# A change to a kernel

A Trainium2 kernel in Tile. Each change is traced through the code before it is run; then its result is given, and at the end why.

## The inputs

From the reference program:

~~~python
D_MODEL = 1024
BATCH = 1
SEQ = 1024
DEPTH = 1
GRID_W = 64
CTX_LEN = 256
D_BRANCH = D_MODEL // 2
NA_HEAD_DIM = 64
NA_HEADS = D_BRANCH // NA_HEAD_DIM
WIN_ROWS = 8
WIN_COLS = 16
Q_COLS = 16
BAND_COLS = min(Q_COLS + WIN_COLS, GRID_W)
SHORT_CONV_W = 3
CONF_CONV_W = 31
N_BRANCH = 3
EPS = 1e-6
NEG_INF = -1e30
A_Q = 0 * D_BRANCH
A_K = 1 * D_BRANCH
A_V = 2 * D_BRANCH
A_Z = 3 * D_BRANCH
B_B = 4 * D_BRANCH
B_C = 5 * D_BRANCH
B_V = 6 * D_BRANCH
B_Z = 7 * D_BRANCH
C_GLU = 8 * D_BRANCH
C_Z = 10 * D_BRANCH
GATES = 11 * D_BRANCH
D_IN = GATES + N_BRANCH * D_MODEL
kernel_name = 'hybrid_na_shortconv_conformer_dit'
_drawn_inputs = setup_inputs
def setup_inputs(seed: int = 0) -> dict:
    key = jax.random.key(seed)
    ks = jax.random.split(key, 20)
    def nrm(k, shape, scale):
        return jax.random.normal(k, shape, jnp.float32) * scale
    return {
        'x': nrm(ks[0], (BATCH, SEQ, D_MODEL), 1.0),
        'c': nrm(ks[1], (BATCH, D_MODEL), 1.0),
        'ctx': nrm(ks[2], (BATCH, CTX_LEN, D_MODEL), 1.0),
        'c_ctx': nrm(ks[3], (D_MODEL,), 1.0),
        'norm_g': 1.0 + nrm(ks[4], (DEPTH, D_MODEL), 0.05),
        'w_ada': nrm(ks[5], (DEPTH, D_MODEL, 3 * D_MODEL), D_MODEL ** -0.5),
        'b_ada': nrm(ks[6], (DEPTH, 3 * D_MODEL), 0.02),
        'w_in': nrm(ks[7], (DEPTH, D_MODEL, D_IN), D_MODEL ** -0.5),
        'q_norm_g': 1.0 + nrm(ks[8], (DEPTH, NA_HEAD_DIM), 0.05),
        'k_norm_g': 1.0 + nrm(ks[9], (DEPTH, NA_HEAD_DIM), 0.05),
        'rpb': nrm(ks[10], (DEPTH, NA_HEADS, 2 * WIN_ROWS - 1, 2 * WIN_COLS - 1), 0.1),
        'conv_short_w': nrm(ks[11], (DEPTH, SHORT_CONV_W, D_BRANCH), SHORT_CONV_W ** -0.5),
        'conv_conf_w': nrm(ks[12], (DEPTH, CONF_CONV_W, D_BRANCH), CONF_CONV_W ** -0.5),
        'conv_conf_b': nrm(ks[13], (DEPTH, D_BRANCH), 0.02),
        'ln_conf_g': 1.0 + nrm(ks[14], (DEPTH, D_BRANCH), 0.05),
        'ln_conf_b': nrm(ks[15], (DEPTH, D_BRANCH), 0.02),
        'w_out_a': nrm(ks[16], (DEPTH, D_BRANCH, D_MODEL), D_BRANCH ** -0.5),
        'w_out_b': nrm(ks[17], (DEPTH, D_BRANCH, D_MODEL), D_BRANCH ** -0.5),
        'w_out_c': nrm(ks[18], (DEPTH, D_BRANCH, D_MODEL), D_BRANCH ** -0.5),
        'w_o': nrm(ks[19], (DEPTH, D_MODEL, D_MODEL), D_MODEL ** -0.5),
    }
def setup_inputs(seed=0):
    import zlib
    import numpy as np
    out = dict(_drawn_inputs(seed))
    spreads = {}
    factors = {'ctx': 3.369,
     'q_norm_g': 8.0,
     'k_norm_g': 8.0,
     'rpb': 49.503,
     'conv_conf_b': 8.0,
     'ln_conf_g': 7.172,
     'ln_conf_b': 27.228}
    for name, (base, spread) in spreads.items():
        noise = np.random.default_rng([zlib.crc32(name.encode()), seed]).standard_normal(out[name].shape)
        drawn = base * np.exp(spread * noise) if base else spread * noise
        out[name] = __import__('jax').numpy.asarray(drawn.astype(out[name].dtype))
    for name, factor in factors.items():
        out[name] = (out[name] * factor).astype(out[name].dtype)
    return out
~~~

## The kernel

This version passes the check below. Parts that the changes do not touch are left out, as marked.

~~~python
from contextlib import ExitStack
import concourse.bass as bass
import concourse.tile as tile
from concourse import mybir
from concourse._compat import with_exitstack
from concourse.masks import make_identity
F32 = mybir.dt.float32
F32R = mybir.dt.float32r
BF16 = mybir.dt.bfloat16
AF = mybir.ActivationFunctionType
ALU = mybir.AluOpType
AX = mybir.AxisListType
PSUM = bass.MemoryType.PSUM
DRAM = bass.MemoryType.DRAM
P = 128
D = 1024
KT = 8
S = 1024
L = 256
EPS = 1e-6
HD = 64
IMG_W = 48
TYPE_OFF = (0, 288, 672)
MASK_N = 960
MASK_PAD = 1024
WARM = 10
NT = 2
ROWS = 14
LAG = 3
EARLY = 6
RAW1 = 6
CTX_AT = (8, 3, 3, 3)
LO_POOL, LO_POOL2, W_POOL = (7,), (4, 5, 6, 7), (0, 1, 2, 4, 5, 6)
CTX_ROWS = {0: 1, 1: 2, 2: 3, 3: 4, 4: 5, 5: 6, 6: 7, 7: 7}
@with_exitstack
def tile_hybrid(ctx: ExitStack, tc, x, xT, cx, cond, crow, ng, w_ada, b_ada, wqkv, wz,
# ... lines 37 to 39 left out
    cst = ctx.enter_context(tc.tile_pool(name="cst", bufs=1))
    hctx = ExitStack()
    hp_pool = hctx.enter_context(tc.tile_pool(name="hT", bufs=1))
    edge = ctx.enter_context(tc.tile_pool(name="edge", bufs=1, side="right"))
    edge.tile([P, 32], F32, name="edge")
    rp = ctx.enter_context(tc.tile_pool(name="rp", bufs=6, side="right"))
    wctx = ExitStack()
    wp = wctx.enter_context(tc.tile_pool(name="w", bufs=9, side="right"))
    dram = ctx.enter_context(tc.tile_pool(name="dram", bufs=1, space=DRAM))
    mctx = ExitStack()
    ps_m = mctx.enter_context(tc.tile_pool(name="ps_m", bufs=2, space=PSUM))
    ps_q = mctx.enter_context(tc.tile_pool(name="ps_q", bufs=1, space=PSUM))
    cst.tile([P, 56], F32, name="pad0")
    ident = cst.tile([P, P], F32, name="ident")
    make_identity(nc, ident)
    ones = cst.tile([P, P], F32, name="ones")
    pool.memset(ones, 1.0)
    half_neg = cst.tile([P, 8], F32, name="half_neg")
    pool.memset(half_neg, -0.5)
    def const(src, shape, name):
        t = cst.tile(shape, F32, name=name)
        nc.sync.dma_start(t, src)
        return t
    def rsqrt_mean(dst, ss, n, k):
        pool.tensor_scalar(out=dst, in0=ss, scalar1=1.0 / n, scalar2=EPS, op0=ALU.mult, op1=ALU.add)
        pool.tensor_tensor(out=dst, in0=dst, in1=half_neg[:, :k], op=ALU.pow)
    def split_chunk(src, n, lo_eng, raw=None):
        wp = state["wp"]
        if raw is None:
            raw = wp.tile([P, 384], F32, tag="wr", name="wr", bufs=3)
            nc.sync.dma_start(raw[:, :n], src)
        hi = wp.tile([P, 384], F32R, tag="wh", name="wh")
        act.copy(hi[:, :n], raw[:, :n])
        lo = wp.tile([P, 384], F32R, tag="wl", name="wl")
        state["lo"] = lo_eng.tensor_tensor(out=lo[:, :n], in0=raw[:, :n], in1=hi[:, :n].bitcast(F32), op=ALU.subtract)
        return hi, lo
    def load_w(src, kts, lo_eng):
        parts = []
        for k0 in range(0, kts, 3):
            n = min(3, kts - k0)
            hi, lo = split_chunk(src[:, k0 * P : (k0 + n) * P], n * P, lo_eng)
            for i in range(n):
                parts.append((hi[:, i * P : (i + 1) * P], lo[:, i * P : (i + 1) * P]))
        return parts
    def mm3(ps, terms):
        n = len(terms)
        for i, (ah, al, bh, bl) in enumerate(terms):
            pe.matmul(ps, ah, bh, start=i == 0, stop=False)
            pe.matmul(ps, ah, bl, start=False, stop=False)
            pe.matmul(ps, al, bh, start=False, stop=i == n - 1)
    def qkv_weights(hp):
        return [split_chunk(wqkv[hp, :, k * 384 : (k + 1) * 384], 384, (dve, pool)[k % 2]) for k in range(KT)]
    vd = [dram.tile([S, P], F32, name=f"vd{i}") for i in range(4)]
    yad = [dram.tile([P, S], F32, name=f"yad{i}") for i in range(4)]
    ud = [dram.tile([P, S], F32, name=f"ud{i}") for i in range(4)]
    zad = [dram.tile([P, S], F32, name=f"zad{i}") for i in range(4)]
    zbd = [dram.tile([P, S], F32, name=f"zbd{i}") for i in range(4)]
    ysd = [[[dram.tile([P, S], F32, name=f"ysd{n}{i}{h}") for h in range(2)] for i in range(4)] for n in range(2)]
    zcd = [dram.tile([P, S], F32, name=f"zcd{i}") for i in range(4)]
    cvd = [dram.tile([P, S], F32, name=f"cvd{i}") for i in range(4)]
    gd = [dram.tile([P, S], F32, name=f"gd{i}") for i in range(3 * KT)]
    td = [[dram.tile([P, 512], F32, name=f"td{i}{j}") for j in range(4)] for i in range(4)]
    ZA, BG, CG, BV, BZ, CA, CGL, CZ, GT = 0, 4, 8, 12, 16, 20, 24, 28, 32
    B512 = [slice(0, 512), slice(512, 1024)]
    state = {"wp": wp}
    qg8 = cst.tile([P, 1], F32, name="qg8")
    kgn = cst.tile([P, 1], F32, name="kgn")
    def qkv(hp, w=None, cts=None, first=(), psc=None, mid=None):
        w = w or qkv_weights(hp)
        qT = a1.tile([P, S], F32, tag="qT", name="qT")
        kT = a1.tile([P, 8, P], F32, tag="kT", name="kT")
        kcT = a1.tile([P, L], F32, tag="kcT", name="kcT")
        tms = []
        def image(ts):
            for t in ts:
# ... lines 115 to 117 left out
                else:
                    ps = ps_m.tile([P, 512], F32, tag="m", name="ps")
                    mm3(ps[:, :384], [(hcols(0, k, sl), hcols(1, k, sl), w[k][0], w[k][1]) for k in range(KT)])
                tm = a1.tile([P, 256], F32, tag="tm", name="tm", bufs=5)
                raw = a1.tile([P, 384], F32, tag="raw", name="raw", bufs=3)
# ... lines 123 to 126 left out
                if t % 4 == 3:
                    hf = t // 4
                    ps = ps_q.tile([P, 512], F32, tag="q", name="psq")
# ... lines 130 to 133 left out
                    ps = ps_q.tile([P, 512], F32, tag="q", name="psk")
# ... lines 135 to 139 left out
        def values():
            vb = a1.tile([P, 8, P], F32, tag="vb", name="vb")
            vsrc = vd[hp].rearrange("(r j c) d -> j r c d", r=16, j=8, c=8)
            for j in range(8):
                nc.sync.dma_start(vb[:, j, :], vsrc[j])
            return vb
        def context():
            if not state["vc"]:
                a1.tile([P, 2 * L], F32R, tag="cht", name="cht", bufs=4)
            state["vc"] = 1
            vc = [a1.tile([P, 2, P], F32R, tag=f"vc{h}", name="vc") for h in range(2)]
            pc = psc or [ps_m.tile([P, 512], F32, tag="m", name="psc"), ps_q.tile([P, 512], F32, tag="q", name="psc")]
            for k in range(KT):
                if cts:
                    cht = cts[k // 2][:, k % 2]
                else:
                    cht = a1.tile([P, 2 * L], F32R, tag="cht", name="cht", bufs=4)
# ... lines 157 to 164 left out
            pst_ = ps_q.tile([P, 512], F32, tag="q", name="pskc")
            for t in range(2):
                tm = a1.tile([P, 256], F32, tag="tm", name="tmc", bufs=5)
                raw = a1.tile([P, 384], F32, tag="raw", name="rawc", bufs=3)
# ... lines 169 to 188 left out
        state[hp] = (qT, kT, kcT, vb, vc)
    def norm(ps, dst, n):
        sq = a1.tile([P, 256], F32, tag="sqh", name="sqh", bufs=1)
        act.activation(sq[:, : n * HD], ps, AF.Square)
        ss = cst.tile([P, 4], F32, tag="ssh", name="ssh", bufs=3)
        dve.tensor_reduce(out=ss[:, :n], in_=sq[:, : n * HD].rearrange("p (h d) -> p h d", d=HD), axis=AX.X, op=ALU.add)
        rsqrt_mean(ss[:, :n], ss[:, :n], HD, n)
        dve.tensor_tensor(out=dst.rearrange("p (h d) -> p h d", d=HD), in0=ps.rearrange("p (h d) -> p h d", d=HD),
                          in1=ss[:, :n].rearrange("p (h o) -> p h o", o=1).broadcast_to([P, n, HD]), op=ALU.mult)
    hlf = [[hp_pool.tile([P, 2, 512], F32R, name=f"ha{k}") for k in range(KT)]]
    def hcols(part, k, sl):
        o = sl.start // 512
        return hlf[o][k][:, part, sl.start - o * 512 : sl.stop - o * 512]
    chd = dram.tile([KT, P, 2 * L], F32, name="chd")
    def tmp(name="tmp"):
        return rp.tile([P, 512], F32, tag="tmp", name=name)
    a1ctx = ExitStack()
    a1 = a1ctx.enter_context(tc.tile_pool(name="a1", bufs=1))
    A_t = cst.tile([P, KT, 2], F32, name="A_t")
    state["vc"] = 0
    B_t = cst.tile([P, KT, 2], F32, name="B_t")
    def glu(i, load=None):
        for _ in glu_steps(i, load):
            pass
    def glu_steps(i, load=None):
# ... lines 214 to 216 left out
        for b in range(2):
            ps = ps_m.tile([P, 512], F32, tag="m", name="gps")
# ... lines 219 to 224 left out
        for b in range(2):
            ps = ps_m.tile([P, 512], F32, tag="m", name="aps")
# ... lines 227 to 229 left out
    with tc.tile_pool(name="st", bufs=1) as st, tc.tile_pool(name="ps_t", bufs=1, space=PSUM) as pst:
        zr = rp.tile([P, 512], F32R, tag="tmp", name="zr")
        dve.tensor_copy(zr, half_neg[:, 0:1].broadcast_to([P, 512]))
        warm = pst.tile([P, 512], F32, tag="t", name="warm", bufs=NT)
        for i in range(WARM):
            pe.matmul(warm, zr[:, :P], zr, start=True, stop=True)
        def row4k(name, dt=F32):
            return st.tile([P, D], dt, tag="row", name=name, bufs=ROWS)
        def four(t):
            return t.rearrange("p (a b n) -> p a b n", a=2, b=2)
        def two(t):
            return t.rearrange("p (a n) -> p a n", a=2)
        cond_t = const(cond, [P, KT, 2], "cond_t")
        sig = cst.tile([P, KT, 2], F32, name="sig")
        act.activation(sig, cond_t, AF.Sigmoid)
        dve.tensor_tensor(out=cond_t, in0=cond_t, in1=sig, op=ALU.mult)
        def silu_rows(i):
            r = row4k("sc1") if i else st.tile([P, D], F32, name="sc")
            for h in range(2):
                ps = pst.tile([P, 512], F32, tag="t", name="c_ps", bufs=NT)
                for k in range(4):
                    pe.transpose(out=ps[:, k * P : k * P + P], in_=cond_t[:, 4 * h + k, i : i + 1].broadcast_to([P, P]), identity=ident)
                if i:
                    act.copy(r[:, B512[h]], ps)
                else:
                    dve.tensor_copy(r[:, B512[h]], ps)
            return four(r)
        def load_w_ada(k):
            ws = []
            for j in (1, 0):
                w = four(hp_pool.tile([P, D], F32, tag=f"hb{7 - 2 * k - j}", name="wada") if 2 * k + j < EARLY else row4k("wada"))
                nc.sync.dma_start(w, four(w_ada[j, k]))
                ws.append(w)
            return ws
        def load_x(src, t, x_):
            nc.sync.dma_start(x_, four(src[t * P : (t + 1) * P, :]))
            return x_
        def normed(xt, eng=dve):
            sq = st.tile([P, 2, 2, 256], BF16, tag="sq", name="sq")
            ss = st.tile([P, 1], F32, tag="ss", name="ss", bufs=2)
            act.activation(sq, xt, AF.Square, accum_out=ss)
            rs = st.tile([P, 1], F32, tag="rs", name="rs", bufs=2)
            rsqrt_mean(rs, ss, D, 1)
            eng.tensor_scalar(out=xt, in0=xt, scalar1=rs, scalar2=None, op0=ALU.mult)
            return xt
        def modulated(k, tiles, i, hi, lo, on=act, sub=dve):
            n = len(tiles) * P
            pt = pst.tile([P, 512], F32, tag="t", name="xT_ps", bufs=NT)
# ... lines 278 to 281 left out
            xh = st.tile([P, 512], F32, tag="xh", name="xh", bufs=3)
# ... lines 283 to 290 left out
        b1 = cst.tile([P, KT], F32, name="b1")
        pool.tensor_scalar(out=b1, in0=b_t[:, 8:16], scalar1=1.0, scalar2=None, op0=ALU.add)
        x0 = [load_x(x, t, four(a1.tile([P, D], F32, tag=("qT", "kT", "vb")[t], name="xt")) if t < 3 else four(row4k("xt"))) for t in range(4)]
        wa = [load_w_ada(0)]
        scx = silu_rows(1)
        first = [ps_m.tile([P, 512], F32, tag="m", name="ps") for t in range(2)]
        first += [pst.tile([P, 512], F32, tag="k", name="ps", bufs=3) for t in range(3)]
        first.append(ps_q.tile([P, 512], F32, tag="q", name="ps"))
        dx = st.tile([P, KT, 2], F32, name="dx")
        w0 = []
        def image_ada(k):
            junk = st.tile([P, 2, 2, 256], BF16, tag="junk", name="junk", bufs=1)
            da = st.tile([P, 2], F32, tag="da", name="da", bufs=2)
            for j in range(2):
                dve.scalar_tensor_tensor(out=junk, in0=wa[k][j], scalar=1.0, in1=sc, op0=ALU.mult, op1=ALU.mult,
                                         accum_out=da[:, j : j + 1])
            dve.tensor_scalar(out=A_t[:, k, 0:1], in0=da[:, 0:1], scalar1=b1[:, k : k + 1], scalar2=ng_t[:, k : k + 1], op0=ALU.add, op1=ALU.mult)
            state["ada"] = dve.tensor_scalar(out=B_t[:, k, 0:1], in0=da[:, 1:2], scalar1=b_t[:, k : k + 1], scalar2=None, op0=ALU.add)
        def ctx_ada(i):
            k, j = i // 2, i % 2
            w, d = wa[k][j], dx[:, k, j : j + 1]
            if i not in CTX_ROWS:
                junk = st.tile([P, 2, 2, 256], BF16, tag="junk", name="junk", bufs=1)
                dve.scalar_tensor_tensor(out=junk, in0=w, scalar=1.0, in1=scx, op0=ALU.mult, op1=ALU.mult, accum_out=d)
            else:
                pool.tensor_tensor(out=w, in0=w, in1=scx, op=ALU.mult)
                sq = st.tile([P, 2, 2, 256], BF16, tag="sq", name="sq")
                act.activation(sq, w, AF.Identity, accum_out=d)
# ... lines 319 to 322 left out
        def outer(k, ts):
            for t in ts:
                o, sl = first[t][:, :384], slice(t * P, t * P + P)
                pe.matmul(o, hcols(0, k, sl), w0[k][0], start=k == 0, stop=False)
                pe.matmul(o, hcols(0, k, sl), w0[k][1], start=False, stop=False)
                pe.matmul(o, hcols(1, k, sl), w0[k][0], start=False, stop=k == KT - 1)
        hlf.append([])
        def second(k):
            hlf[1].append(hp_pool.tile([P, 2, 512], F32R, tag=f"hb{k}", name=f"hb{k}"))
            modulated(k, x1, 0, hcols(0, k, slice(512, 768)), hcols(1, k, slice(512, 768)), act, (dve, pool)[k in LO_POOL2])
            outer(k, (4, 5))
# ... lines 334 to 361 left out
        def rest_image():
            x1 = [normed(load_x(x, t, four(row4k("xt")))) for t in (6, 7)]
            for k in range(KT):
                modulated(k, x1, 0, hcols(0, k, slice(768, S)), hcols(1, k, slice(768, S)), (act, dve)[k % 4 > 0])
# ... lines 366 to 371 left out
        def load_rows(src):
            hi, lo = row4k("ghi", F32R), row4k("glo", F32R)
            for o in range(0, D, 384):
                sl = slice(o, min(o + 384, D))
                raw = wp.tile([P, 384], F32, tag="wr", name="wr", bufs=3)
                n = sl.stop - o
                nc.sync.dma_start(raw[:, :n], src[:, sl])
                act.copy(hi[:, sl], raw[:, :n])
                dve.tensor_tensor(out=lo[:, sl], in0=raw[:, :n], in1=hi[:, sl].bitcast(F32), op=ALU.subtract)
            return [(hi[:, k * P : k * P + P], lo[:, k * P : k * P + P]) for k in range(KT)]
        def context_h():
            for k in range(0, KT, 2):
                c = two(row4k("ch0", F32R))
                for i in range(2):
                    modulated(k + i, xc, 1, c[:, i, :L], c[:, i, L:], dve, pool)
                nc.sync.dma_start(chd[k : k + 2].rearrange("k p n -> p k n"), c.bitcast(F32))
                ch0.append(c)
        def middle():
            g = glu_steps(0, load_rows)
            for c in (0, 1, 0):
                context_h() if c else next(g, None)
# ... lines 393 to 397 left out
        qkv(0, w0, ch0, first, [pst.tile([P, 512], F32, tag="k", name="psc", bufs=3) for _ in range(2)], middle)
        w1 = [split_chunk(wqkv[1, :, k * 384 : k * 384 + 384], 384, (dve, pool)[k % 2], w1raw[k] if k < RAW1 else None)
              for k in range(KT)]
    with tc.tile_pool(name="at", bufs=1, reuse_waits="tile") as at, \
            tc.tile_pool(name="ps_s", bufs=1, space=PSUM) as ps_s, \
            tc.tile_pool(name="ps_p", bufs=2, space=PSUM) as ps_p:
        mk = []
        mka = at.tile([P, 2, MASK_PAD], BF16, name="mka")
# ... lines 406 to 414 left out
        for h in range(2):
            t = at.tile([P, S], F32R, name=f"qlz{h}")
# ... lines 417 to 419 left out
        for i in range(4):
            t = at.tile([P, 768], F32, name=f"pbuf{i}")
# ... lines 422 to 424 left out
        def stacks(hp, h):
# ... lines 426 to 428 left out
            qd = at.tile([P, S], F32R, tag=f"qd{h}", name="qd")
            ql = qlz[h]
            ks = at.tile([P, 8, P], F32R, tag=f"ks{h}", name="ks")
            kc = at.tile([P, L], F32R, tag=f"kc{h}", name="kc")
            vs = at.tile([P, 8, P], F32R, tag=f"vs{h}", name="vs")
# ... lines 434 to 443 left out
        def attend(hp):
            ya = at.tile([P, 16, 64], F32, tag="ya", name="ya", bufs=1)
            for h in range(2):
# ... lines 447 to 451 left out
                for hf in range(2):
                    v = at.tile([P, 12, IMG_W], F32, tag="vimg", name="vimg", bufs=2)
                    nc.sync.dma_start(v, rpbs[head, :, 4 - 4 * hf : 16 - 4 * hf])
                    vt.append(v)
                for cb in range(4):
# ... lines 457 to 461 left out
                    for hf in range(2):
                        bias = at.tile([P, 384], F32, tag="bias", name="bias", bufs=3)
# ... lines 464 to 467 left out
                        sl = ps_s.tile([P, 512], F32, tag="sl", name="sl")
                        sc = ps_s.tile([P, 512], F32, tag="sc", name="sc")
# ... lines 470 to 476 left out
                        mn = cst.tile([P, 4], F32, tag="mn", name="mn", bufs=4)
# ... lines 478 to 490 left out
                    py = ps_s.tile([P, 512], F32, tag="py", name="py")
                    for g in range(0, n + 2, 2):
                        m = min(2, n + 2 - g)
                        pp = ps_p.tile([P, 512], F32, tag="pp", name="pp")
# ... lines 495 to 499 left out
                        ph = at.tile([P, 512], F32R, tag="ph", name="ph", bufs=3)
                        act.copy(ph[:, : m * 256], pp[:, : m * 256])
                        plo = at.tile([P, 512], F32R, tag="plo", name="plo", bufs=3)
                        dve.tensor_tensor(out=plo[:, : m * 256], in0=pp[:, : m * 256], in1=ph[:, : m * 256].bitcast(F32), op=ALU.subtract)
                        for c in range(m):
                            a = chunks[g + c][1]
                            cs_ = slice(c * 256, c * 256 + 256)
                            pe.matmul(py[:, :256], a, ph[:, cs_], start=g + c == 0, stop=False)
                            state["py"] = pe.matmul(py[:, :256], a, plo[:, cs_], start=False, stop=g + c == n + 1)
                    yl = at.tile([P, 256], F32, tag="yl", name="yl", bufs=2)
                    act.copy(yl[hs], py[os, :256])
                    dve.tensor_tensor(out=ya[hs, :, cb * 16 : cb * 16 + 16],
                                      in0=py[hs, :256].rearrange("p (r c) -> p r c", c=16),
                                      in1=yl[hs].rearrange("p (r c) -> p r c", c=16), op=ALU.add)
            nc.sync.dma_start(yad[hp], ya.rearrange("p r c -> p (r c)"))
        def plain(ct, dst, gate=False):
            w = load_w(wz[ct], KT, pool)
            for b in range(2):
                ps = ps_m.tile([P, 512], F32, tag="m", name="zaps")
                mm3(ps, [(w[k][0], w[k][1], hcols(0, k, B512[b]), hcols(1, k, B512[b])) for k in range(KT)])
                t = tmp("flt")
                act.activation(t, ps, AF.Sigmoid)
                if not gate:
                    dve.tensor_tensor(out=t, in0=ps, in1=t, op=ALU.mult)
                nc.sync.dma_start(dst[:, B512[b]], t)
        def h_sums(j):
            def whole(o, k):
                t = tmp("hsum")
                pool.tensor_tensor(out=t, in0=hlf[o][k][:, 0].bitcast(F32), in1=hlf[o][k][:, 1].bitcast(F32), op=ALU.add)
                return t
            def less(i, a, b):
                pool.tensor_tensor(out=b, in0=a, in1=b, op=ALU.subtract)
                nc.sync.dma_start(td[i][j], b)
            t1, b12 = whole(0, j), whole(1, j)
            less(0, b12, t1)
            b22 = whole(1, 4 + j)
            less(2, b22, b12)
            less(1, b22, t1)
            b21 = whole(0, 4 + j)
            less(3, b21, t1)
        for hp in range(4):
            attend(hp)
            if hp < 3:
                qkv(hp + 1, w1 if hp == 0 else None)
            if hp < 3:
                with tc.issue_after(state["bias"].ins):
                    for j in ((0,), (1, 2), (3,))[hp]:
                        h_sums(j)
# ... lines 548 to 554 left out
    sp = sctx.enter_context(tc.tile_pool(name="sp", bufs=1, reuse_waits="tile"))
# ... lines 556 to 558 left out
    def s512(name, tag="s", bufs=5, dt=F32):
        return sp.tile([P, 512], dt, tag=tag, name=name, bufs=bufs)
    def split(hi, lo, src, eng):
        act.copy(hi, src)
        eng.tensor_tensor(out=lo, in0=src, in1=hi.bitcast(F32), op=ALU.subtract)
    def sub(eng, dst, a, b):
        eng.tensor_tensor(out=dst, in0=a, in1=b, op=ALU.subtract)
    def pair(t):
        return t[:, 0], t[:, 1]
    B11 = [pair(hlf[0][j]) for j in range(4)]
    B21 = [pair(hlf[0][4 + j]) for j in range(4)]
    B22 = [pair(hlf[1][4 + j]) for j in range(4)]
    T = [[pair(sp.tile([P, 2, 512], F32R, name=f"T{i}_{j}")) for j in range(4)] for i in (1, 2, 3)]
    T4 = [pair(hlf[1][j]) for j in range(4)]
    def load_t(blocks, i):
        for j in range(4):
            hi, lo = blocks[j]
            nc.sync.dma_start(lo.bitcast(F32), td[i][j])
            split(hi, lo, lo.bitcast(F32), dve)
    for i in (1, 0, 2):
        load_t(T[i], i)
    with tc.issue_after(state["py"].ins):
        for i in (6, 7):
            plain(GT + 2 * KT + i, gd[2 * KT + i], True)
    mctx.close()
    wctx.close()
    gctx = ExitStack()
    wq = gctx.enter_context(tc.tile_pool(name="wq", bufs=1, side="right", reuse_waits="tile"))
    ps_g = gctx.enter_context(tc.tile_pool(name="ps_g", bufs=6, space=PSUM, reuse_waits="tile"))
    ps_c = gctx.enter_context(tc.tile_pool(name="ps_c", bufs=1, space=PSUM, reuse_waits="tile"))
    def bank(name):
        return ps_g.tile([P, 512], F32, tag="g", name=name)
    def conv_steps():
        for i in range(4):
            u = sp.tile([P, 1056], F32, tag="upad", name="upad", bufs=2)
# ... lines 594 to 596 left out
            acc = [ps_c.tile([P, 512], F32, tag=f"cv{b}", name="cv") for b in range(2)]
            for j in range(31):
                for b in range(2):
                    src = u[:, j + b * 512 : j + b * 512 + 512]
                    if j == 0:
                        dve.tensor_scalar(out=acc[b], in0=src, scalar1=cf_t[:, i, 0:1], scalar2=None, op0=ALU.mult)
                    else:
                        dve.scalar_tensor_tensor(out=acc[b], in0=src, scalar=cf_t[:, i, j : j + 1], in1=acc[b], op0=ALU.mult, op1=ALU.add)
                yield
            for b in range(2):
                y = ev("cvo")
                act.activation(y, acc[b], AF.Identity, bias=cfb_t[:, i : i + 1])
                nc.sync.dma_start(cvd[i][:, B512[b]], y)
    conv = conv_steps()
    def conv_step(n):
        for _ in range(n):
            next(conv, None)
    def wsplit(src, eng):
        hi = wq.tile([P, 512], F32R, tag="wh", name="wh", bufs=8)
        lo = wq.tile([P, 512], F32R, tag="wl", name="wl", bufs=8)
        split(hi, lo, src, eng)
        return hi, lo
    def product(ps, w, blocks, first, last):
        for j in range(4):
            ks = slice(j * P, j * P + P)
            wh, wl = w[0][:, ks], w[1][:, ks]
            bh, bl = blocks[j]
            pe.matmul(ps, wh, bh, start=first and j == 0, stop=False, skip_group_check=True)
            pe.matmul(ps, wh, bl, start=False, stop=False, skip_group_check=True)
            pe.matmul(ps, wl, bh, start=False, stop=last and j == 3, skip_group_check=True)
    def add(ps, t, name):
        o = tmp(name)
        dve.tensor_tensor(out=o, in0=ps, in1=t, op=ALU.add)
        return o
    def ev(name):
        return sp.tile([P, 512], F32, tag="ev", name=name, bufs=4)
    def group(ct0, ct1, use0, use1, few=pool):
        raw = []
        for ct in (ct0, ct1):
            r = wq.tile([P, D], F32, tag="wr", name="wr", bufs=3)
            nc.sync.dma_start(r, wz[ct])
            raw += [r[:, :512], r[:, 512:]]
        a11, a12, a21, a22 = raw
        s1, s2, s3, s4 = (s512(f"s{i}") for i in (1, 2, 3, 4))
        a = bank("ga")
        product(a, wsplit(a11, pool), B11, True, True)
        p1 = ev("p1")
        act.copy(p1, a)
        pool.tensor_tensor(out=s1, in0=a21, in1=a22, op=ALU.add)
        sub(pool, s2, s1, a11)
        f = bank("gf")
        product(f, wsplit(s2, pool), T[1], True, True)
        u2 = ev("u2")
        dve.tensor_tensor(out=u2, in0=f, in1=p1, op=ALU.add)
        yield
        c = bank("gc")
        product(c, wsplit(s1, pool), T[0], True, True)
        v = ev("v")
        dve.tensor_tensor(out=v, in0=c, in1=u2, op=ALU.add)
        sub(pool, s3, a11, a21)
        d = bank("gd")
        product(d, wsplit(s3, pool), T[2], True, True)
        use1(1, add(d, v, "c22"))
        conv_step(4)
        product(a, wsplit(a12, pool), B21, False, True)
        use0(0, a)
        sub(few, s4, a12, s2)
        e = bank("ge")
        product(e, wsplit(s4, dve), B22, True, True)
        use0(1, add(e, v, "c12"))
        yield
        product(d, wsplit(a22, few), T4, False, True)
        use1(0, add(d, u2, "c21"))
        conv_step(3)
    def last_two(cts, uses):
        raw, sums = [], []
        for n, (ct0, ct1) in enumerate(cts):
            r = []
            for ct in (ct0, ct1):
                t = sp.tile([P, S], F32, tag="y", name="wry", bufs=2) if n else wq.tile([P, D], F32, tag="wr", name="wr", bufs=3)
                nc.sync.dma_start(t, wz[ct])
                r += [t[:, :512], t[:, 512:]]
            raw.append(r)
        two = range(2)
        def s_(n, a, b, op, name):
            t = s512(name)
            pool.tensor_tensor(out=t, in0=a, in1=b, op=op)
            return t
        x, y, z, d, a = ([None] * 2 for _ in range(5))
        s1 = [s_(n, raw[n][2], raw[n][3], ALU.add, "s1") for n in two]
        for n in two:
            c = bank("gc")
            product(c, wsplit(s1[n], pool), T[0], True, True)
            x[n] = ev("px")
            act.copy(x[n], c)
        s2 = [s_(n, s1[n], raw[n][0], ALU.subtract, "s2") for n in two]
        for n in two:
            f = bank("gf")
            product(f, wsplit(s2[n], pool), T[1], True, True)
            y[n] = ev("py")
            act.copy(y[n], f)
            dve.tensor_tensor(out=x[n], in0=f, in1=x[n], op=ALU.add)
        s3 = [s_(n, raw[n][0], raw[n][2], ALU.subtract, "s3") for n in two]
        for n in two:
            d[n] = bank("gd")
            product(d[n], wsplit(s3[n], pool), T[2], True, True)
            z[n] = add(d[n], x[n], "pz")
        for n in two:
            product(d[n], wsplit(raw[n][3], pool), T4, False, True)
            dve.tensor_tensor(out=y[n], in0=d[n], in1=y[n], op=ALU.add)
        for n in two:
            a[n] = bank("ga")
            product(a[n], wsplit(raw[n][0], pool), B11, True, True)
            for t in (x[n], z[n], y[n]):
                dve.tensor_tensor(out=t, in0=a[n], in1=t, op=ALU.add)
            uses[n][1](1, z[n])
            uses[n][1](0, y[n])
        s4 = [s_(n, raw[n][1], s2[n], ALU.subtract, "s4") for n in two]
        for n in two:
            product(a[n], wsplit(raw[n][1], pool), B21, False, True)
            uses[n][0](0, a[n])
        for n in two:
            e = bank("ge")
            product(e, wsplit(s4[n], dve), B22, True, True)
            dve.tensor_tensor(out=x[n], in0=e, in1=x[n], op=ALU.add)
            uses[n][0](1, x[n])
    open_ = []
    def run(*args):
        g = group(*args)
        next(g)
        if open_:
            next(open_.pop(), None)
        next(g)
        open_.append(g)
    def gate_out(i):
        def use(b, t):
            o = tmp("gate") if b == 0 else t
            act.activation(o, t, AF.Sigmoid)
            nc.sync.dma_start(gd[i][:, B512[b]], o)
        return use
    def zc_out(i):
        def use(b, t):
            o = tmp("zc")
            act.activation(o, t, AF.Sigmoid)
            dve.tensor_tensor(out=o, in0=t, in1=o, op=ALU.mult)
            nc.sync.dma_start(zcd[i][:, B512[b]], o)
        return use
    gates = iter([KT + k for k in range(KT)] + list(range(KT)) + [2 * KT + k for k in range(KT - 2)])
    def gate_pair():
        i, j = next(gates), next(gates)
        run(GT + i, GT + j, gate_out(i), gate_out(j))
    def spill_split(t, n, i, b, eng):
        hi, lo = (s512(nm, "hs", 4, F32R) for nm in ("ysh", "ysl"))
        split(hi, lo, t, eng)
        for h, o in enumerate((hi, lo)):
            nc.sync.dma_start(ysd[n][i][h][:, B512[b]], o.bitcast(F32))
    def a_result(i, b):
        if i < 4:
            y, z = ev("yain"), ev("zain")
            nc.sync.dma_start(y, yad[i][:, B512[b]])
            nc.sync.dma_start(z, zad[i][:, B512[b]])
            pool.tensor_tensor(out=y, in0=z, in1=y, op=ALU.mult)
            spill_split(y, 1, i, b, pool)
    def b_start(i):
        u = sp.tile([P, 1026], F32, tag="bu", name="bu", bufs=1)
        pool.memset(u[:, 0:1], 0.0)
        pool.memset(u[:, 1025:1026], 0.0)
        held = {}
        def meet(b, t):
            if b == 0 and b not in held:
                c = tmp("c11")
                act.copy(c, t)
                t = c
            if b in held:
                pool.tensor_tensor(out=u[:, 1 + b * 512 : 513 + b * 512], in0=held[b], in1=t, op=ALU.mult)
            held[b] = t
        run(CG + i, BV + i, meet, meet, dve)
        return u
    def b_end(i, u):
        y = sp.tile([P, S], F32, tag="y", name="by", bufs=2)
# ... lines 777 to 779 left out
        def last(b, t):
            z = ev("zb")
            nc.sync.dma_start(z, zbd[i][:, B512[b]])
            (pool if b else dve).tensor_tensor(out=z, in0=t, in1=z, op=ALU.mult)
            pool.tensor_tensor(out=z, in0=z, in1=y[:, B512[b]], op=ALU.mult)
            spill_split(z, 0, i, b, dve)
        g = next(gates)
        run(BG + i, GT + g, last, gate_out(g), dve)
    halves = [(i, b) for i in range(4) for b in range(2)]
# ... lines 789 to 796 left out
    for i in range(5):
        if i in (0, 2):
            run(CZ + i, CZ + i + 1, zc_out(i), zc_out(i + 1))
        else:
            gate_pair()
        conv_step(1)
        a_result(*halves.pop(0))
    next(open_.pop(), None)
    conv_step(200)
    rest = list(gates)
    last_two([(GT + rest[0], GT + rest[1]), (GT + rest[2], GT + rest[3])],
             [(gate_out(rest[0]), gate_out(rest[1])), (gate_out(rest[2]), gate_out(rest[3]))])
    gctx.close()
    sctx.close()
    hctx.close()
    wp = ctx.enter_context(tc.tile_pool(name="w2", bufs=9, side="right", reuse_waits="tile"))
    state["wp"] = wp
    kinds = (("mt", 8), ("cv", 4), ("ya0", 4), ("yb", 8), ("ya1", 4), ("bp", 0))
    pools = {n: (ctx.enter_context(tc.tile_pool(name=n, bufs=1, reuse_waits="tile")), k) for n, k in kinds}
    bp = pools["bp"][0]
    ps_x = ctx.enter_context(tc.tile_pool(name="ps_x", bufs=6, space=PSUM, reuse_waits="tile"))
    ps_l = ctx.enter_context(tc.tile_pool(name="ps_l", bufs=2, space=PSUM, reuse_waits="tile"))
    def big(name, n=S, dt=F32):
        return bp.tile([P, n], dt, tag="big", name=name, bufs=10)
    def of(kind, name, dt=F32R):
        p, k = pools[kind]
        return p.tile([P, S], dt, tag=kind, name=name, bufs=k)
    lng_t = const(lng, [P, 4], "lng_t")
    lnb_t = const(lnb, [P, 4], "lnb_t")
    cst.tile([P, 16], F32, name="pad1")
    onesr = cst.tile([P, P], F32R, name="onesr")
    cst.tile([P, 112], F32, name="pad2")
    act.copy(onesr, ones)
    def loaded(src, name, t=None):
        t = big(name) if t is None else t
        nc.sync.dma_start(t, src)
        return t
    def loaded_y(n, i, name):
        out = []
        for h in range(2):
            t = of(("ya0", "ya1")[i // 2] if n else "yb", name)
            nc.sync.dma_start(t.bitcast(F32), ysd[n][i][h])
            out.append(t)
        return out
    mt = [None] * KT
    mfin = []
    def merge(br, ys, beside=lambda dm, b: None):
        for dm in range(KT):
            w = load_w(wout[br, dm], 4, dve if dm % 2 else pool)
            gs = loaded(gd[br * KT + dm], "gs")
            if br == 1:
                mt[dm] = of("mt", "mt", F32)
            for b in range(2):
                sl = B512[b]
                ps = ps_x.tile([P, 512], F32, tag="x", name="ops")
                mm3(ps, [(w[k][0], w[k][1], ys[k][0][:, sl], ys[k][1][:, sl]) for k in range(4)])
                if br == 1:
                    dve.tensor_tensor(out=mt[dm][:, sl], in0=ps, in1=gs[:, sl], op=ALU.mult)
                else:
                    dve.tensor_tensor(out=gs[:, sl], in0=ps, in1=gs[:, sl], op=ALU.mult)
                    (pool if br == 0 else dve).tensor_tensor(out=mt[dm][:, sl], in0=mt[dm][:, sl], in1=gs[:, sl], op=ALU.add)
                beside(dm, b)
            if br == 2:
                place = ("ya0", "ya0", "ya1", "ya1", "cv", "cv", None, None)[dm]
                mh, ml = (of(place, n) if place else big(n, dt=F32R) for n in ("mh", "ml"))
                for b in range(2):
                    split(mh[:, B512[b]], ml[:, B512[b]], mt[dm][:, B512[b]], dve)
                mfin.append((mh, ml))
    yb_s = [loaded_y(0, i, "yb") for i in range(4)]
    cv = []
    yc_s = []
    ya_s = []
    gate = cst.tile([P, KT], F32, name="gate")
    def ltmp(name):
        return bp.tile([P, 512], F32, tag="ltmp", name=name, bufs=2)
    def col_sums(src_fn, res):
        for b in range(2):
            ps = ps_l.tile([P, 512], F32, tag="l", name="sums")
            ready = []
            def total(i, hi, lo):
                pe.matmul(ps, onesr, hi, start=i == 0, stop=False)
                pe.matmul(ps, onesr, lo, start=False, stop=i == 3)
            for i in range(4):
                s = src_fn(i, b)
                hi = bp.tile([P, 512], F32R, tag="lnh", name="lnh", bufs=3)
                lo = bp.tile([P, 512], F32R, tag="lnl", name="lnl", bufs=3)
                split(hi, lo, s, dve)
                ready.append((i, hi, lo))
                if i:
                    total(*ready.pop(0))
                yield
            total(*ready.pop(0))
            res.append(ps)
    def square(i, b):
        t = ltmp("sq")
        act.activation(t, cv[i][:, B512[b]], AF.Square)
        return t
    def norm_steps():
        cv.extend(loaded(cvd[i], "cvin", of("cv", "cvin", F32)) for i in range(4))
        yield
        sums = []
        yield from col_sums(lambda i, b: cv[i][:, B512[b]], sums)
        for b in range(2):
            for i in range(4):
                dve.scalar_tensor_tensor(out=cv[i][:, B512[b]], in0=sums[b], scalar=-1.0 / 512, in1=cv[i][:, B512[b]], op0=ALU.mult, op1=ALU.add)
                yield
        sums = []
        yield from col_sums(square, sums)
        var = cst.tile([P, KT], F32, name="var")
        for b in range(2):
            for t in range(4):
                j = ltmp("junk")
                dve.tensor_tensor_reduce(j[:, :P], sums[b][:, t * P : (t + 1) * P], ident, 1.0, 0.0, ALU.mult, ALU.add,
                                         var[:, b * 4 + t : b * 4 + t + 1])
            yield
        rsqrt_mean(var, var, 512, KT)
        yield
        rstd = []
        diags = []
        for b in range(2):
            j = ltmp("diag")
            for t in range(4):
                dve.tensor_scalar(out=j[:, t * P : t * P + P], in0=ident, scalar1=var[:, b * 4 + t : b * 4 + t + 1], scalar2=None, op0=ALU.mult)
            diags.append(j)
        yield
        yield
        for b in range(2):
            ps = ps_l.tile([P, 512], F32, tag="l", name="rstd")
            pe.matmul(ps, ones, diags[b], start=True, stop=True)
            rstd.append(ps)
        yield
        for i in range(4):
            z = loaded(zcd[i], "zcin")
            yh, yl_ = (of("yb", n) for n in ("ych", "ycl"))
            for b in range(2):
                c = cv[i][:, B512[b]]
                dve.tensor_tensor(out=c, in0=rstd[b], in1=c, op=ALU.mult)
                t = ltmp("lsg")
                act.activation(t, c, AF.Sigmoid, bias=lnb_t[:, i : i + 1], scale=lng_t[:, i : i + 1])
                act.activation(c, c, AF.Identity, bias=lnb_t[:, i : i + 1], scale=lng_t[:, i : i + 1])
                pool.tensor_tensor(out=c, in0=c, in1=t, op=ALU.mult)
                yield
                pool.tensor_tensor(out=z[:, B512[b]], in0=z[:, B512[b]], in1=c, op=ALU.mult)
                split(yh[:, B512[b]], yl_[:, B512[b]], z[:, B512[b]], dve)
                yield
            yc_s.append((yh, yl_))
    def gate_steps():
        cr = big("cr")
        nc.sync.dma_start(cr, crow[0:1, :].broadcast_to([P, D]))
        crs = big("crs")
        act.activation(crs, cr, AF.Sigmoid)
        pool.tensor_tensor(out=crs, in0=crs, in1=cr, op=ALU.mult)
        for k in range(KT):
            gw = big("gw")
            nc.sync.dma_start(gw, w_ada[2, k])
            yield
            dve.tensor_tensor_reduce(gw, gw, crs, 1.0, 0.0, ALU.mult, ALU.add, gate[:, k : k + 1])
        dve.tensor_tensor(out=gate, in0=gate, in1=b_t[:, 16:24], op=ALU.add)
    steps = norm_steps()
    gsteps = gate_steps()
    def beside_b(dm, b):
        if (dm, b) == (4, 0):
            ya_s.extend(loaded_y(1, i, "ya") for i in range(4))
        for _ in range(3 if dm > 1 else 0):
            next(steps, None)
    def beside_a(dm, b):
        for _ in range(1 + b):
            next(steps, None)
    merge(1, yb_s, beside_b)
    merge(0, ya_s, beside_a)
    for _ in steps:
        pass
    merge(2, yc_s, lambda dm, b: next(gsteps, None))
    for _ in gsteps:
        pass
    for dm in range(KT):
        w = load_w(wo[dm], KT, pool if dm % 2 else dve)
        xr = big("xr")
        nc.sync.dma_start(xr, xT[dm])
        for b in range(2):
            ps = ps_x.tile([P, 512], F32, tag="x", name="fin")
            sl = B512[b]
            mm3(ps, [(w[k][0], w[k][1], mfin[k][0][:, sl], mfin[k][1][:, sl]) for k in range(KT)])
            o = tmp("o")
            dve.scalar_tensor_tensor(out=o, in0=ps, scalar=gate[:, dm : dm + 1], in1=xr[:, sl], op0=ALU.mult, op1=ALU.add)
            nc.sync.dma_start(out[dm, :, sl], o)
def _mask():
    import numpy as np
    m = np.zeros((2, P, MASK_N), np.float32)
    for hf in range(2):
        for ty, cb in enumerate((0, 1, 3)):
            j0, j1 = max(0, 2 * cb - 1), min(8, 2 * cb + 3)
            r = np.arange(8)[:, None] + 8 * hf
            kr = np.arange(12)[None, :] + 4 * hf
            rs = np.clip(r - 4, 0, 8)
            okr = (kr >= rs) & (kr < rs + 8)
            c = np.arange(16)[:, None] + 16 * cb
            kc = np.arange(j0 * 8, j1 * 8)[None, :]
            st = np.clip(c - 8, 0, 48)
            okc = ((kc >= st) & (kc < st + 16)).reshape(16, j1 - j0, 8)
            ok = okr[:, None, None, :, None] & okc[None, :, :, None, :]
            n = (j1 - j0) * 96
            m[hf, :, TYPE_OFF[ty] : TYPE_OFF[ty] + n] = np.where(ok, 0.0, 1e30).reshape(P, n)
    return m
def arrays(i):
# ... lines 1002 to 1009 left out
    return {
        "x": c(x),
        "xT": c(x.T).reshape(KT, P, S),
        "cx": c(a["ctx"][0]),
        "cond": c(np.stack([a["c"][0], a["c_ctx"]], -1).reshape(KT, P, 2).transpose(1, 0, 2)),
        "crow": c(a["c"].reshape(1, D)),
# ... lines 1016 to 1019 left out
        "wz": c(w_in[:, 1536:].reshape(KT, P, 56, P).transpose(2, 1, 0, 3)).reshape(56, P, D),
        "wout": c(np.stack([a[n][0] for n in ("w_out_a", "w_out_b", "w_out_c")])
                  .reshape(3, 4, P, KT, P).transpose(0, 3, 2, 1, 4)).reshape(3, KT, P, 512),
        "wo": c(a["w_o"][0].reshape(KT, P, KT, P).transpose(2, 1, 0, 3)).reshape(KT, P, D),
        "qg": c(np.tile(a["q_norm_g"][0], 2).reshape(P, 1)),
        "kg": c(np.tile(a["k_norm_g"][0], 2).reshape(P, 1)),
# ... lines 1026 to 1033 left out
def build(ins):
    import concourse.bacc as bacc
    nc = bacc.Bacc("TRN2", target_bir_lowering=False, num_devices=1, dynamic_dma_scratch_size=1024)
    aps = {n: nc.dram_tensor(f"in_{n}", v.shape, F32, kind="ExternalInput").ap() for n, v in ins.items()}
    out = nc.dram_tensor("out_0", (KT, P, S), F32, kind="ExternalOutput").ap()
    with tile.TileContext(nc, schedule_with_timeline_sim=True) as tc:
        tile_hybrid(tc, **aps, out=out)
    return nc
def kernel(**inputs):
    from concourse.bass_utils import run_bass_kernel_spmd
    import numpy as np
    ins = arrays(inputs)
    nc = build(ins)
    r = run_bass_kernel_spmd(nc, [{f"in_{n}": v for n, v in ins.items()}], core_ids=[0])
    return np.ascontiguousarray(r.results[0]["out_0"].reshape(D, S).T).reshape(1, S, D)
~~~

## The check

Each version is built for the chip and then run in the instruction-level simulator with its race detector on. The run must end, and the outputs must be finite and agree with the reference within bounds. A version can fail by a data race, a semaphore race, a deadlock, NaN or inf, wrong values, a read of memory that it has not written, or a refusal by the build. The simulator fills memory that was never written with NaN and refuses most reads of bytes that still belong to an earlier tile. Tile gives a tile its slot at its first write; tiles of one tag take their slots in the order in which the code first writes them, while other ready work may be reordered; a deadlock over slots is found when the kernel is built.

## Change 1, to the kernel above

~~~diff
--- before.py
+++ after.py
@@ -809,15 +809,26 @@
     gctx.close()
     sctx.close()
     hctx.close()
-    wp = ctx.enter_context(tc.tile_pool(name="w2", bufs=9, side="right", reuse_waits="tile"))
-    state["wp"] = wp
+    w2 = ctx.enter_context(tc.tile_pool(name="w2", bufs=1, side="right", reuse_waits="tile"))
+    def wraw(src):
+        raw = w2.tile([P, 512], F32, tag="wr", name="wr", bufs=4)
+        nc.sync.dma_start(raw, src)
+        return raw
+    def w512(src, eng):
+        hi = w2.tile([P, 512], F32R, tag="wh", name="wh", bufs=6)
+        lo = w2.tile([P, 512], F32R, tag="wl", name="wl", bufs=6)
+        split(hi, lo, src, eng)
+        return hi, lo
+    def load4(src, eng):
+        hi, lo = w512(wraw(src), eng)
+        return [(hi[:, k * P : k * P + P], lo[:, k * P : k * P + P]) for k in range(4)]
     kinds = (("mt", 8), ("cv", 4), ("ya0", 4), ("yb", 8), ("ya1", 4), ("bp", 0))
     pools = {n: (ctx.enter_context(tc.tile_pool(name=n, bufs=1, reuse_waits="tile")), k) for n, k in kinds}
     bp = pools["bp"][0]
     ps_x = ctx.enter_context(tc.tile_pool(name="ps_x", bufs=6, space=PSUM, reuse_waits="tile"))
     ps_l = ctx.enter_context(tc.tile_pool(name="ps_l", bufs=2, space=PSUM, reuse_waits="tile"))
     def big(name, n=S, dt=F32):
-        return bp.tile([P, n], dt, tag="big", name=name, bufs=10)
+        return bp.tile([P, n], dt, tag="big", name=name, bufs=11)
     def of(kind, name, dt=F32R):
         p, k = pools[kind]
         return p.tile([P, S], dt, tag=kind, name=name, bufs=k)
@@ -842,7 +853,7 @@
     mfin = []
     def merge(br, ys, beside=lambda dm, b: None):
         for dm in range(KT):
-            w = load_w(wout[br, dm], 4, dve if dm % 2 else pool)
+            w = load4(wout[br, dm], dve if dm % 2 else pool)
             gs = loaded(gd[br * KT + dm], "gs")
             if br == 1:
                 mt[dm] = of("mt", "mt", F32)
@@ -854,14 +865,23 @@
                     dve.tensor_tensor(out=mt[dm][:, sl], in0=ps, in1=gs[:, sl], op=ALU.mult)
                 else:
                     dve.tensor_tensor(out=gs[:, sl], in0=ps, in1=gs[:, sl], op=ALU.mult)
-                    (pool if br == 0 else dve).tensor_tensor(out=mt[dm][:, sl], in0=mt[dm][:, sl], in1=gs[:, sl], op=ALU.add)
+                    (pool if br == 0 or b == 0 else dve).tensor_tensor(out=mt[dm][:, sl], in0=mt[dm][:, sl], in1=gs[:, sl], op=ALU.add)
                 beside(dm, b)
             if br == 2:
-                place = ("ya0", "ya0", "ya1", "ya1", "cv", "cv", None, None)[dm]
-                mh, ml = (of(place, n) if place else big(n, dt=F32R) for n in ("mh", "ml"))
-                for b in range(2):
-                    split(mh[:, B512[b]], ml[:, B512[b]], mt[dm][:, B512[b]], dve)
-                mfin.append((mh, ml))
+                j = dm % 4
+                if dm < 4:
+                    part(MB11, "ya0", j, mt[j][:, :512])
+                    pool.tensor_tensor(out=mt[j][:, :512], in0=mt[j][:, 512:], in1=mt[j][:, :512], op=ALU.subtract)
+                    part(MT1, "ya1", j, mt[j][:, :512])
+                else:
+                    part(MB21, "cv", j, mt[dm][:, :512])
+                    part(MB22, None, j, mt[dm][:, 512:])
+    MB11, MB21, MB22, MT1, MT2, MT3, MT4 = ([None] * 4 for _ in range(7))
+    def part(blocks, kind, j, src):
+        t = of(kind, "mb") if kind else big("mb", dt=F32R)
+        t = t.rearrange("p (a n) -> p a n", a=2)
+        blocks[j] = pair(t)
+        split(*blocks[j], src, dve)
     yb_s = [loaded_y(0, i, "yb") for i in range(4)]
     cv = []
     yc_s = []
@@ -961,7 +981,8 @@
             next(steps, None)
     def beside_a(dm, b):
         for _ in range(1 + b):
-            next(steps, None)
+            if next(steps, 0) == 0:
+                next(gsteps, None)
     merge(1, yb_s, beside_b)
     merge(0, ya_s, beside_a)
     for _ in steps:
@@ -969,17 +990,69 @@
     merge(2, yc_s, lambda dm, b: next(gsteps, None))
     for _ in gsteps:
         pass
-    for dm in range(KT):
-        w = load_w(wo[dm], KT, pool if dm % 2 else dve)
-        xr = big("xr")
-        nc.sync.dma_start(xr, xT[dm])
-        for b in range(2):
-            ps = ps_x.tile([P, 512], F32, tag="x", name="fin")
-            sl = B512[b]
-            mm3(ps, [(w[k][0], w[k][1], mfin[k][0][:, sl], mfin[k][1][:, sl]) for k in range(KT)])
+    def third_sums(blocks, kind, a, b):
+        for j in range(4):
+            o = a(j) if kind == "mt" else b(j)
+            dve.tensor_tensor(out=o, in0=a(j), in1=b(j), op=ALU.subtract)
+            part(blocks, kind, j, o)
+    first, second = (lambda j: mt[j][:, :512]), (lambda j: mt[j][:, 512:])
+    b21, b22 = (lambda j: mt[4 + j][:, :512]), (lambda j: mt[4 + j][:, 512:])
+    def fin_bank(name):
+        return ps_x.tile([P, 512], F32, tag="x", name=name)
+    def part_sum(name):
+        return bp.tile([P, 512], F32, tag=("lnh", "lnl")[state["ps"] % 2], name=name, bufs=3)
+    def fin(d0):
+        def put(n, b, t):
             o = tmp("o")
-            dve.scalar_tensor_tensor(out=o, in0=ps, scalar=gate[:, dm : dm + 1], in1=xr[:, sl], op0=ALU.mult, op1=ALU.add)
-            nc.sync.dma_start(out[dm, :, sl], o)
+            dve.scalar_tensor_tensor(out=o, in0=t, scalar=gate[:, d0 + n : d0 + n + 1], in1=xr[n][:, B512[b]], op0=ALU.mult, op1=ALU.add)
+            nc.sync.dma_start(out[d0 + n, :, B512[b]], o)
+        state["ps"] = state.get("ps", 1) + 1
+        a11, a12, a21, a22 = (wraw(wo[d0 + n][:, B512[h]]) for n in range(2) for h in range(2))
+        s12, s34 = big("s12"), big("s34")
+        s1, s2, s3, s4 = s12[:, :512], s12[:, 512:], s34[:, :512], s34[:, 512:]
+        a = fin_bank("fa")
+        product(a, w512(a11, pool), MB11, True, True)
+        p1 = part_sum("p1")
+        act.copy(p1, a)
+        pool.tensor_tensor(out=s1, in0=a21, in1=a22, op=ALU.add)
+        c = fin_bank("fc")
+        product(c, w512(s1, pool), MT1, True, True)
+        v = part_sum("v")
+        dve.tensor_tensor(out=v, in0=c, in1=p1, op=ALU.add)
+        sub(pool, s2, s1, a11)
+        sub(pool, s4, a12, s2)
+        e = fin_bank("fe")
+        product(e, w512(s4, pool), MB22, True, True)
+        x = part_sum("x")
+        act.copy(x, e)
+        product(a, w512(a12, pool), MB21, False, True)
+        xr = [loaded(xT[d0 + n], "xr") for n in range(2)]
+        put(0, 0, a)
+        sub(pool, s3, a11, a21)
+        yield
+        f = fin_bank("ff")
+        product(f, w512(s2, pool), MT2, True, True)
+        dve.tensor_tensor(out=v, in0=f, in1=v, op=ALU.add)
+        dve.tensor_tensor(out=p1, in0=f, in1=p1, op=ALU.add)
+        pool.tensor_tensor(out=x, in0=x, in1=v, op=ALU.add)
+        put(0, 1, x)
+        d = fin_bank("fd")
+        product(d, w512(s3, pool), MT3, True, True)
+        dve.tensor_tensor(out=v, in0=d, in1=v, op=ALU.add)
+        put(1, 1, v)
+        yield
+        product(d, w512(a22, pool), MT4, False, True)
+        dve.tensor_tensor(out=p1, in0=d, in1=p1, op=ALU.add)
+        put(1, 0, p1)
+        yield
+    third_sums(MT2, "yb", b22, first)
+    f0, f1, f2, f3 = (fin(d) for d in (0, 2, 4, 6))
+    next(f0)
+    third_sums(MT3, "yb", b22, second)
+    next(f1)
+    third_sums(MT4, "mt", b21, first)
+    for f in (f0, f1, f0, f2, f1, f2, f3, f3, f2, f3):
+        next(f)
 def _mask():
     import numpy as np
     m = np.zeros((2, P, MASK_N), np.float32)
~~~

### Trace

1. Hunks in order.
 - Hunk 1: pool `w2` becomes `bufs=1` with tags `wr` (4 × [P,512]), `wh` (6) and `wl` (6). `wraw`, `w512` and `load4` are added, and `big` goes from 10 to 11 slots.
 - Hunk 2: `merge` loads weights by `load4`.
 - Hunk 3: the `mt` add for b == 0 moves to pool in branch 2. `mh`/`ml` give way to `part` tiles in tags `ya0`, `ya1`, `cv` and `big`, with an in-place subtract on `mt[j][:, :512]`.
 - Hunk 4: `beside_a` advances `gsteps` once `steps` is exhausted.
 - Hunk 5: the final loop becomes four generators `fin(d0)`, interleaved, using `MT2..MT4`, banks of tag `x`, and tags `lnh`/`lnl`, `big`, `wr`, `wh`, `wl`.

2. Space. `w2` before: 3·1536 + 9·1536 + 9·1536 = 32256 bytes. After: 4·2048 + 12·2048 = 32768. `big` adds 4096, so growth is 4608 bytes. Printed late pools: `mt` 32768, `cv` 16384, `ya0` 16384, `yb` 32768, `ya1` 16384, `bp` 11·4096 + 2·2048 + 6·2048 = 61440, `w2` 32768, `rp` 12288, `edge` 128; sum 221312. Active memory is 229376 and the build asks for 1024 of DMA scratch, leaving about 6,900 bytes for `cst`. Its printed tiles (`ident`, `ones`, `onesr` 512 each, pads 224, 64 and 448, small ones) come to roughly 3 KiB. Some `cst` tiles are in omitted lines, so the total is not exact, but it points to a fit.

3. Hunk 2. `wout[br, dm]` is [P,512]; `wraw` loads 512 columns, and `load4` returns four 128-column pairs. The consumer `w[k][0], w[k][1]` for k < 4 matches. Two or three `dm` fit in six `wh` slots, and each is released by its matmuls.

4. Hunk 3. Do the new tiles wait on something live? `ya0` and `ya1` (4 each) held `ya_s`, whose last reads are in `merge(0, ...)`. `cv` is last read in `norm_steps`, drained before `merge(2, ...)`. `MB11[j]` is split from `mt[j][:, :512]` before the pool subtract overwrites it with B12−B11, and Tile orders that write after read. The pool add reads `mt` and `gs` in SBUF only, which respects the Trainium skill's PSUM page, where GpSimd may not touch PSUM. These slots close.

5. Hunk 4. Yields of `norm_steps`, from printed lines: 1+8+8+8+2+1+2+1+16 = 47. `beside_b` takes 36, and `beside_a` makes 24 calls. Eleven return None; `None == 0` is false. The twelfth exhausts `steps`, returns 0 and starts `gsteps`. Thirteen advances cover its 8 yields and the final `gate` add, so `gate` is complete before `fin`. `norm_steps` is complete before `merge(2)`.

6. Algebra of `fin`. `v` = P5+P1, then +P6; `p1` = P1+P6; `x` = P3+`v` = C12; `v`+P7 = C22; `d` = P7 + a22·`MT4`, and `p1`+`d` = C21. T2 = B22−T1 is written into `first`, T3 = B22−B12 into `second`, T4 = B21−T2 into `mt[4+j]`. Signs agree with Winograd's form. `MT4[j]` in tag `mt` can take the slot of `mt[j]`, whose last read is the subtract written just before that `part`. This closes.

7. Banks and sums. Bank `a` is read by `act.copy(p1, a)`, then accumulated with `start=False`; no other `start=True` reaches that bank, so its bits stay set. `part_sum` tags: `state["ps"]` is 2, 3, 4, 5 for f0..f3, and all three calls fall in stage 1. f0 thus uses `lnh` and f1 `lnl`; f2 starts after f0's third stage and f3 after f1's. Three buffers suffice. Each generator is advanced exactly three times and has three yields, so no StopIteration.

8. `big` in `fin`. Four `MB22` tiles stay to the end, leaving 7. f0 takes `s12`, `s34` and two `xr`; f1 takes `s12`, `s34` and one `xr`. f1's second `xr` must wait for f0's stage 2, which frees `s12` after `w512(s2, pool)`. Does that stage need f1's second `xr`? Only f1's `put(1, ...)` does, in later stages. No cycle by this tag.

9. `wr` in `fin`. The line `a11, a12, a21, a22 = (wraw(...) ...)` fills all 4 slots for f0. Last reads within f0: `a12` in `w512(a12, pool)` and in `s4`, stage 1; `a11` and `a21` in `sub(pool, s3, a11, a21)`, stage 1; `a22` in `w512(a22, pool)`, after the second yield, stage 3. So stage 1 of f0 gives back three slots, not four.
 f1 then starts through `next(f1)` and writes four `wr` tiles. Its `a11`, `a12`, `a21` get the three freed slots. Its `a22` can only take the slot of f0's `a22`, so it waits for f0's stage 3.

10. Can f0's stage 3 run ahead of f1's stage 1? Written order after `next(f0)` is `next(f1)`, then the loop f0 (stage 2), f1 (stage 2), f0 (stage 3). First writes of tag `wh` follow: f0 `a11, s1, s4, a12`; f1 `a11, s1, s4, a12`; f0 `s2, s3`; f1 `s2, s3`; f0 `a22`. Tiles of one tag are first written in code order, so f0's `wh` for `a22` stands behind f1's `wh` for `s1`.
 f1's `s1` comes from `pool.tensor_tensor(out=s1, in0=a21, in1=a22, op=ALU.add)`, which reads f1's `a22`. That load waits for f0's `a22` to be released, which needs f0's `w512(a22)`, whose `hi` tile waits behind f1's `s1`. The cycle is: f1 `a22` load → f0 split of `a22` → `wh` order → f1 split of `s1` → f1 `s1` → f1 `a22` load.

11. Does anything open the cycle? A spare `wr` slot would, but the tag has `bufs=4` and only `load4` and `fin` use it; `load4` tiles are already free. The earlier `group` holds `ct1` to its last stage as well, but it has three slots for two tiles per group, so the next group finds one spare slot plus the released `ct0`. Here four tiles per generator meet four slots. Even `wh` with free slots does not help, since the order of the tag, not its number, binds.

12. Weighing. Numbers, banks, `gate` and the tag reuse in `part` hold on the printed lines. The slot cycle on `wr` and `wh` is certain on every schedule, because reordering may not pass the first writes of one tag. It would be found while the kernel is built, before any value could be compared. The forecast is a deadlock over slots.

Verdict before the run: it deadlocks (chance of passing: 7 in 100).

### Result

The version deadlocked.

~~~text
DeadlockException: Deadlock detected!
Tile wr_11412 (needed by I-11413, InstDMACopy from kernel.py::815) is waiting for a slot of tag 'wr' (without tag= or offset=, a tile's tag is its name) of pool 'w2' (bufs=4); all of that tag's slots are held by wr_11302, wr_11406, wr_11408, wr_11410.
If the tiles on a line above must be live at the same time, raise bufs= for their tag or give some of them another tag.
  line 1119, in kernel: nc = build(ins)
  line 1112, in build: with tile.TileContext(nc, schedule_with_timeline_sim=True) as tc:
~~~

## Trying a fix

Steps 9 and 10 found it: `wr_11302` is f0's `a22`; `wr_11406`, `wr_11408` and `wr_11410` are f1's first three; `wr_11412` is f1's `a22`. f2 and f3 repeat the pattern. Splitting `a22` in the first stage removes the hold without extra SBUF, unlike a fifth slot.

~~~diff
--- before.py
+++ after.py
@@ -1029,4 +1029,5 @@
         xr = [loaded(xT[d0 + n], "xr") for n in range(2)]
         put(0, 0, a)
+        w22 = w512(a22, pool)
         sub(pool, s3, a11, a21)
         yield
@@ -1042,5 +1043,5 @@
         put(1, 1, v)
         yield
-        product(d, w512(a22, pool), MT4, False, True)
+        product(d, w22, MT4, False, True)
         dve.tensor_tensor(out=p1, in0=d, in1=p1, op=ALU.add)
         put(1, 0, p1)
~~~

All four `wr` tiles of a generator now have their last reads in its first stage, before the next generator's loads. The new hold is on `wh` and `wl`: at most two `w22` pairs live across stages, leaving four of six slots to rotate. The space total is unchanged. `big`, `x` and `lnh`/`lnl` recount without a cycle. Left-out lines and a fault hidden behind the deadlock remain the risk; passing is likelier than not. Chance of passing: 84 in 100.

The patched version passed the check.

The run confirms that the patch cures the deadlock: the build orders all instructions and the values agree, in the check only, not on a chip. That f2 and f3 would have met the same wait follows from the order of the code; no run shows it. No part of the change is given up and no `bufs=` grows, but one `wh` and one `wl` slot per generator stay held from its first stage to its third.

## Why change 1 failed

The rule is the check's statement that tiles of one tag are first written in the order of the code, so a slot cannot come free, whatever else is reordered, when its release needs a first write that stands, within its tag, behind one that needs the waiting tile. Before the change, `split_chunk` read each `wr` tile in the copy and the subtraction written right after its load, so in pool `w2` the code kept no raw weights over a later load.

On a chip. The build stops while the instructions are being ordered, so no program exists and nothing reaches a chip.

On a chip. The build stops while the instructions are being ordered, so no program exists and nothing reaches a chip.

The trace in hindsight. Steps 9 and 10 decided it, and step 11 rightly saw that free `wh` slots would not help.

Step 3 is false in "Two or three `dm` fit in six `wh` slots": `load4` calls `w512` once per `dm`, taking one `wh` tile, so six fit. This does not touch the finding. Step 8 is false in "Four `MB22` tiles stay to the end": their last read is the product into `e` in f3's first stage. The 7 slots that it counts for f0 and f1 are right.

Step 2 left the `cst` total open because of left-out lines. The patched version leaves every slot count as it was and builds, so the space does fit; the counts of step 5 recompute.

To carry over. When generators that share a small tag are interleaved, list the tiles each still holds at every yield and compare them with the slots the next generator fills at once. Then check whether the releasing stage must write a tile of another tag that stands behind the waiting generator's tiles.
